# A change to a kernel

A Trainium2 kernel in Tile. Each change is traced through the code before it is run; then its result is given, and at the end why.

## The inputs

From the reference program:

~~~python
D_MODEL = 1024
BATCH = 1
SEQ = 256
DEPTH = 2
N_MIXERS = 2
N_A_LAYERS = (DEPTH + 1) // 2
N_B_LAYERS = DEPTH // 2
GLA_HEADS = 4
GLA_DK = (D_MODEL // 2) // GLA_HEADS
GLA_DV = D_MODEL // GLA_HEADS
GLA_GATE_RANK = 16
GLA_GATE_NORM = 16.0
GLA_CHUNK = 64
GLA_QK = GLA_HEADS * GLA_DK
GLA_V = GLA_HEADS * GLA_DV
GLA_IN = 2 * GLA_QK + 2 * GLA_V + 2 * GLA_GATE_RANK
DIFF_HEADS = 8
DIFF_DH = D_MODEL // DIFF_HEADS // 2
DIFF_QK = DIFF_HEADS * 2 * DIFF_DH
DIFF_V = DIFF_HEADS * 2 * DIFF_DH
DIFF_IN = 2 * DIFF_QK + DIFF_V
Q_BLOCK = 128
REL_BUCKETS = 32
REL_MAX_DIST = 128
D_FF = 2816
EPS = 1e-6
kernel_name = "hybrid_gla_diffattn_macaron_encoder"
_drawn_inputs = setup_inputs
def setup_inputs(seed: int = 0) -> dict:
    key = jax.random.key(seed)
    ks = jax.random.split(key, 16)
    f32 = jnp.float32
    nrm = lambda k, shape, s: jax.random.normal(k, shape, f32) * s
    return {
        "x": nrm(ks[0], (BATCH, SEQ, D_MODEL), 1.0),
        "norm_g": 1.0 + nrm(ks[1], (DEPTH, 3, D_MODEL), 0.02),
        "ffn_w_gu": nrm(ks[2], (DEPTH, 2, D_MODEL, 2 * D_FF), D_MODEL ** -0.5),
        "ffn_w_down": nrm(ks[3], (DEPTH, 2, D_FF, D_MODEL), D_FF ** -0.5),
        "gla_w_in": nrm(ks[4], (N_A_LAYERS, D_MODEL, GLA_IN), D_MODEL ** -0.5),
        "gla_w_gate2": nrm(ks[5], (N_A_LAYERS, 2, GLA_GATE_RANK, GLA_QK), GLA_GATE_RANK ** -0.5),
        "gla_b_gate": nrm(ks[6], (N_A_LAYERS, 2, GLA_QK), 0.1),
        "gla_o_norm_g": 1.0 + nrm(ks[7], (N_A_LAYERS, GLA_DV), 0.02),
        "gla_w_out": nrm(ks[8], (N_A_LAYERS, GLA_V, D_MODEL), GLA_V ** -0.5),
        "diff_w_in": nrm(ks[9], (N_B_LAYERS, D_MODEL, DIFF_IN), D_MODEL ** -0.5),
        "diff_qk_norm_g": 1.0 + nrm(ks[10], (N_B_LAYERS, 2, DIFF_DH), 0.02),
        "diff_lambda": nrm(ks[11], (N_B_LAYERS, 4, DIFF_DH), 0.1),
        "diff_subln_g": 1.0 + nrm(ks[12], (N_B_LAYERS, 2 * DIFF_DH), 0.02),
        "diff_w_out": nrm(ks[13], (N_B_LAYERS, DIFF_V, D_MODEL), DIFF_V ** -0.5),
        "rel_bias_table": nrm(ks[14], (REL_BUCKETS, DIFF_HEADS), 0.5),
    }
def setup_inputs(seed=0):
    import zlib
    import numpy as np
    out = dict(_drawn_inputs(seed))
    spreads = {}
    factors = {'gla_o_norm_g': 4.221, 'diff_qk_norm_g': 4.228, 'diff_subln_g': 6.63}
    for name, (base, spread) in spreads.items():
        noise = np.random.default_rng([zlib.crc32(name.encode()), seed]).standard_normal(out[name].shape)
        drawn = base * np.exp(spread * noise) if base else spread * noise
        out[name] = __import__('jax').numpy.asarray(drawn.astype(out[name].dtype))
    for name, factor in factors.items():
        out[name] = (out[name] * factor).astype(out[name].dtype)
    return out
~~~

## The kernel

This version passes the check below.

~~~python
import math
from contextlib import ExitStack
import numpy as np
import concourse.bass as bass
import concourse.tile as tile
from concourse import mybir
from concourse._compat import with_exitstack
F32 = mybir.dt.float32
FR = mybir.dt.float32r
I32 = mybir.dt.int32
AF = mybir.ActivationFunctionType
ALU = mybir.AluOpType
AX = mybir.AxisListType
P = 128
T = 256
D = 1024
KD = D // P
FF = 2816
NFB = FF // P
EPS = 1e-6
GH, DK, DV = 4, 128, 256
DH = 8
LAM_INIT = 0.8 - 0.6 * math.exp(-0.3)
LEVELS = (64, 32, 16, 8, 4, 2, 1)
CW = 256
N_STAGE = 3
N_W = 4
LOOK_DMA = 5
LOOK_SPLIT = 2
def weight_plan(w):
    plan = []
    def cols(a, start, width=CW):
        plan.append((a[:, start : start + width], KD, width))
    def ffn(i, j):
        gu, down = w["ffn_w_gu"][i, j], w["ffn_w_down"][i, j]
        for c in range(FF // CW):
            cols(gu, c * CW)
            cols(gu, FF + c * CW)
        for dc in range(D // CW):
            for k0 in range(0, NFB, KD):
                n = min(KD, NFB - k0)
                plan.append((down[k0 * P : (k0 + n) * P, dc * CW : (dc + 1) * CW], n, CW))
    ffn(0, 0)
    gla = w["gla_w_in"][0]
    cols(gla, gla.shape[1] - P, P)
    for c in (0, 2, 1, 3, 4, 5, 6, 7, 8, 9, 10, 11):
        cols(gla, c * CW)
    for c in range(4):
        cols(w["gla_w_out"][0], c * CW)
    ffn(0, 1)
    ffn(1, 0)
    for c in (0, 4, 1, 5, 2, 6, 3, 7, 8, 9, 10, 11):
        cols(w["diff_w_in"][0], c * CW)
    for c in range(4):
        cols(w["diff_w_out"][0], c * CW)
    ffn(1, 1)
    return plan
@with_exitstack
def trunk(ctx: ExitStack, tc: tile.TileContext, ins, out):
    nc = tc.nc
    mm = nc.tensor.matmul
    const = ctx.enter_context(tc.tile_pool(name="const", bufs=1))
    stage = ctx.enter_context(tc.tile_pool(name="stage", bufs=N_STAGE))
    wpool = ctx.enter_context(tc.tile_pool(name="wpool", bufs=N_W))
    xpool = ctx.enter_context(tc.tile_pool(name="xpool", bufs=1))
    ev = ctx.enter_context(tc.tile_pool(name="ev", bufs=2))
    small = ctx.enter_context(tc.tile_pool(name="small", bufs=2))
    psA = ctx.enter_context(tc.tile_pool(name="psA", bufs=6, space=bass.MemoryType.PSUM))
    psB = ctx.enter_context(tc.tile_pool(name="psB", bufs=2, space=bass.MemoryType.PSUM))
    dram = ctx.enter_context(tc.tile_pool(name="dram", bufs=1, space=bass.MemoryType.DRAM))
    plan = weight_plan(ins)
    staged, split = {}, {}
    state = {"dma": 0, "split": 0, "use": 0}
    def prefetch(n):
        while state["dma"] < min(len(plan), n + LOOK_DMA + 1):
            i = state["dma"]
            src, nk, width = plan[i]
            t = stage.tile([P, KD, CW], F32, tag="stage", name=f"stage{i}")
            nc.sync.dma_start(t[:, :nk, :width], src.rearrange("(k p) n -> p k n", p=P))
            staged[i] = t
            state["dma"] += 1
    def split_weights(n):
        while state["split"] < min(len(plan), n + LOOK_SPLIT + 1):
            i = state["split"]
            _, nk, width = plan[i]
            t = staged.pop(i)
            w = wpool.tile([P, KD, 2, CW], FR, tag="w", name=f"w{i}")
            step = 2 if i < 2 else 4
            for k0 in range(0, nk, step):
                ks = slice(k0, min(k0 + step, nk))
                nc.scalar.activation(w[:, ks, 0, :width], t[:, ks, :width], AF.Copy)
                nc.vector.tensor_tensor(
                    out=w[:, ks, 1, :width], in0=t[:, ks, :width],
                    in1=w[:, ks, 0, :width].bitcast(F32), op=ALU.subtract,
                )
            split[i] = w
            state["split"] += 1
    def next_weights():
        n = state["use"]
        state["use"] += 1
        prefetch(n)
        split_weights(n)
        return split.pop(n)
    def mm1(ps, w, ms, act, k, first, last):
        mm(ps, lhsT=w[:, k, 0, ms], rhs=act[:, k, 0, :], start=first, stop=False)
        mm(ps, lhsT=w[:, k, 0, ms], rhs=act[:, k, 1, :], start=False, stop=False)
        mm(ps, lhsT=w[:, k, 1, ms], rhs=act[:, k, 0, :], start=False, stop=last)
    def project1(w, act, name):
        ps = psA.tile([P, 2, T], F32, tag="A", name=name)
        for b in range(2):
            for k in range(KD):
                mm1(ps[:, b, :], w, slice(b * P, (b + 1) * P), act, k, k == 0, k == KD - 1)
        return ps
    def mm3(ps, w, ms, act, k, first, last, wk=None):
        wk = k if wk is None else wk
        mm(ps, lhsT=w[:, wk, 0, ms], rhs=act[:, k, :, :], start=first, stop=False)
        mm(ps[:, 0:T], lhsT=w[:, wk, 1, ms], rhs=act[:, k, 0, :], start=False, stop=last)
    def project(w, act, name):
        banks = []
        for b in range(2):
            ps = psA.tile([P, 512], F32, tag="A", name=f"{name}_{b}")
            for k in range(KD):
                mm3(ps, w, slice(b * P, (b + 1) * P), act, k, k == 0, k == KD - 1)
            banks.append(ps)
        return banks
    def project_tok(w, act, name):
        ps = psA.tile([P, 2, CW], F32, tag="A", name=name)
        for t in range(2):
            ts_ = slice(t * P, (t + 1) * P)
            for k in range(KD):
                mm(ps[:, t, :], lhsT=act[:, k, 0, ts_], rhs=w[:, k, 0, :], start=k == 0, stop=False)
                mm(ps[:, t, :], lhsT=act[:, k, 0, ts_], rhs=w[:, k, 1, :], start=False, stop=False)
                mm(ps[:, t, :], lhsT=act[:, k, 1, ts_], rhs=w[:, k, 0, :], start=False, stop=k == KD - 1)
        return ps
    def join(banks, out_t):
        h = ev.tile([P, 2, T], F32, tag="half", name="half")
        for b, ps in enumerate(banks):
            nc.scalar.copy(h[:, b, :], ps[:, T:512])
            nc.vector.tensor_tensor(out=out_t[:, b, :], in0=ps[:, 0:T], in1=h[:, b, :], op=ALU.add)
    def rsqrt(v, shape, name):
        y = small.tile(shape, F32, tag=f"rs_y{shape[1]}", name=f"{name}_y")
        t = small.tile(shape, F32, tag=f"rs_t{shape[1]}", name=f"{name}_t")
        nc.vector.tensor_scalar(out=t.bitcast(I32), in0=v.bitcast(I32), scalar1=1, scalar2=None, op0=ALU.logical_shift_right)
        nc.vector.tensor_scalar(out=y.bitcast(I32), in0=t.bitcast(I32), scalar1=-1.0, scalar2=float(0x5F3759DF), op0=ALU.mult, op1=ALU.add)
        for _ in range(3):
            nc.vector.scalar_tensor_tensor(out=t, in0=y, scalar=-0.5, in1=y, op0=ALU.mult, op1=ALU.mult)
            nc.vector.tensor_tensor(out=t, in0=t, in1=v, op=ALU.mult)
            nc.vector.scalar_tensor_tensor(out=y, in0=t, scalar=1.5, in1=y, op0=ALU.add, op1=ALU.mult)
        return y
    cst = const.tile([P, 2 * P + 8], F32, name="cst")
    warm = const.tile([P, 1], F32, name="warm")
    nc.vector.memset(warm, 0.0)
    nc.scalar.activation(warm, warm, AF.Silu)
    nc.scalar.dma_start(cst, ins["c_mats"])
    ident = cst[:, 0:P]
    tri = cst[:, P : 2 * P]
    inv_d, inv_dv, inv_dh2, sel64 = (cst[:, 2 * P + a : 2 * P + b] for a, b in ((0, 1), (1, 2), (2, 3), (4, 6)))
    NG = 48
    rows = const.tile([NG, P], F32, name="rows")
    nc.scalar.dma_start(rows, ins["norm_g"].rearrange("l s (k p) -> (l s k) p", p=P))
    par = const.tile([P, NG], F32, name="par")
    par2 = const.tile([P, 5], F32, name="par2")
    def load_params():
        rows2 = const.tile([5, P], F32, name="rows2")
        nc.sync.dma_start(rows2[0:2, :], ins["gla_o_norm_g"].rearrange("o (k p) -> (o k) p", p=P))
        nc.sync.dma_start(rows2[2:3, :], ins["diff_subln_g"])
        for i in range(2):
            for j in range(2):
                nc.sync.dma_start(rows2[3 + i : 4 + i, j * 64 : (j + 1) * 64], ins["diff_qk_norm_g"][0, i : i + 1, :])
        pst = psB.tile([P, 512], F32, tag="B", name="ps_rows2")
        nc.tensor.transpose(out=pst[:, 0:5], in_=rows2, identity=ident[0:5, 0:5])
        nc.scalar.copy(par2, pst[:, 0:5])
    x = xpool.tile([P, KD, T], F32, tag="x", name="x")
    class Norm:
        def __init__(self, idx):
            self.idx = idx
            self.x2 = xpool.tile([P, KD, 2, T], FR, tag="x2", name=f"x2_{idx}")
            self.acc = ev.tile([P, T], F32, tag="acc", name=f"acc{idx}")
        def block(self, d):
            self.split(d, x[:, d, :])
            self.square(d)
        def split(self, d, src):
            g = par[:, self.idx * KD + d : self.idx * KD + d + 1]
            nc.scalar.activation(self.x2[:, d, 0, :], src, AF.Copy, scale=g)
            nc.vector.scalar_tensor_tensor(
                out=self.x2[:, d, 1, :], in0=src, scalar=g,
                in1=self.x2[:, d, 0, :].bitcast(F32), op0=ALU.mult, op1=ALU.subtract,
            )
        def square(self, d):
            if d == 0:
                nc.scalar.activation(self.acc, x[:, d, :], AF.Square)
            else:
                sq = ev.tile([P, T], F32, tag="sq", name="sq")
                nc.scalar.activation(sq, x[:, d, :], AF.Square)
                nc.vector.tensor_tensor(out=self.acc, in0=self.acc, in1=sq, op=ALU.add)
        def finish(self):
            self.stats()
            self.spread()
        def stats(self):
            ps = psB.tile([P, 512], F32, tag="B", name=f"ps_ms{self.idx}")
            for t in range(2):
                mm(ps[:, t : t + 1], lhsT=self.acc[:, t * P : (t + 1) * P], rhs=inv_d, start=True, stop=True)
            self.var = small.tile([P, 2], F32, tag="var", name=f"var{self.idx}")
            nc.vector.tensor_scalar(out=self.var, in0=ps[:, 0:2], scalar1=EPS, scalar2=None, op0=ALU.add)
            self.r = rsqrt(self.var, [P, 2], f"r{self.idx}")
        def spread(self):
            ps = psB.tile([P, 512], F32, tag="B", name=f"ps_r{self.idx}")
            for t in range(2):
                mm(ps[:, t * P : (t + 1) * P], lhsT=self.r[:, t : t + 1].broadcast_to([P, P]), rhs=ident, start=True, stop=True)
            self.rb = ev.tile([P, 1, T], F32, tag="rb", name=f"rb{self.idx}")
            nc.scalar.copy(self.rb, ps[:, None, 0:T])
            self.rb2 = self.rb.broadcast_to([P, 2, T])
    def down(act, nk, coef, norm):
        for dc in range(D // CW):
            banks = [psA.tile([P, 512], F32, tag="A", name=f"ps_d{dc}_{b}") for b in range(2)]
            for k0 in range(0, nk, KD):
                w = next_weights()
                n = min(KD, nk - k0)
                for b in range(2):
                    for k in range(n):
                        mm3(banks[b], w, slice(b * P, (b + 1) * P), act, k0 + k, k0 + k == 0, k0 + k == nk - 1, wk=k)
            finish_block(banks, dc, coef, norm)
    def finish_block(banks, dc, coef, norm):
        for b, ps in enumerate(banks):
            d = 2 * dc + b
            for h in range(ps.shape[1] // T):
                nc.vector.scalar_tensor_tensor(
                    out=x[:, d, :], in0=ps[:, h * T : (h + 1) * T], scalar=coef,
                    in1=x[:, d, :], op0=ALU.mult, op1=ALU.add,
                )
            if norm is not None:
                norm.block(d)
        if norm is None:
            store(dc)
    def out_proj(act, norm, parts, late):
        held = []
        for dc in range(2):
            banks = [psA.tile([P, T], F32, tag="A", name=f"ps_w{dc}_{b}") for b in range(2)]
            held.append((banks, next_weights()))
        def slices(banks, w, ks):
            for b in range(2):
                for k in ks:
                    mm1(banks[b], w, slice(b * P, (b + 1) * P), act, k, k == 0, k == KD - 1)
        for n, ks in enumerate(parts):
            for dc in range(2):
                slices(*held[dc], ks)
                if n == len(parts) - 1:
                    finish_block(held[dc][0], dc, 1.0, norm)
            if n < len(late):
                late[n]()
        for dc in range(2, 4):
            ps = psA.tile([P, 2, T], F32, tag="A", name=f"ps_w{dc}")
            banks = [ps[:, b, :] for b in range(2)]
            slices(banks, next_weights(), range(KD))
            finish_block(banks, dc, 1.0, norm)
    def store(dc):
        ps = psB.tile([P, 512], F32, tag="B", name=f"ps_o{dc}")
        for t in range(2):
            for b in range(2):
                nc.tensor.transpose(
                    out=ps[:, t * T + b * P : t * T + (b + 1) * P],
                    in_=x[:, 2 * dc + b, t * P : (t + 1) * P], identity=ident,
                )
        o = ev.tile([P, 2, T], F32, tag="half", name="o_tm")
        nc.scalar.copy(o, ps.rearrange("p (t c) -> p t c", t=2))
        nc.sync.dma_start(out[0].rearrange("(t p) c -> p t c", p=P)[:, :, dc * CW : (dc + 1) * CW], o)
    def first_norm():
        n = Norm(0)
        with ExitStack() as xctx:
            xp = xctx.enter_context(tc.tile_pool(name="xin", bufs=1))
            x_tm = xp.tile([P, 2, D], F32, name="x_tm")
            for t in range(2):
                nc.sync.dma_start(x_tm[:, t, :], ins["x"][0, t * P : (t + 1) * P, :])
            prefetch(0)
            pst = psB.tile([P, 512], F32, tag="B", name="ps_rows")
            nc.tensor.transpose(out=pst[:, 0:NG], in_=rows, identity=ident[0:NG, 0:NG])
            nc.scalar.copy(par, pst[:, 0:NG])
            tiles = []
            for kp in range(KD // 2):
                tiles.append(psA.tile([P, 512], F32, tag="A", name=f"ps_x{kp}"))
            for t in range(2):
                for k in range(KD):
                    nc.tensor.transpose(
                        out=tiles[k // 2][:, (k % 2) * T + t * P : (k % 2) * T + (t + 1) * P],
                        in_=x_tm[:, t, k * P : (k + 1) * P], identity=ident,
                    )
            for k in range(KD):
                n.split(k, tiles[k // 2][:, (k % 2) * T : (k % 2 + 1) * T])
            split_weights(0 - LOOK_SPLIT)
            for kp in range(KD // 2):
                nc.vector.tensor_copy(x[:, 2 * kp : 2 * kp + 2, :], tiles[kp].rearrange("p (k t) -> p k t", k=2))
            for k in range(KD):
                n.square(k)
        return n
    def ffn(norm, nxt, first=False):
        with ExitStack() as fctx:
            fp = fctx.enter_context(tc.tile_pool(name="ffn", bufs=2))
            a2 = fp.tile([P, NFB, 2, T], FR, tag="a2", name="a2", bufs=1)
            for c in range(FF // CW):
                if first and c == 3:
                    load_params()
                    relative_bias()
                pg = project(next_weights(), norm.x2, f"ps_g{c}")
                if c == 0:
                    norm.finish()
                gate = fp.tile([P, 2, T], F32, tag="gate", name="gate")
                join(pg, gate)
                nc.vector.tensor_tensor(out=gate, in0=gate, in1=norm.rb2, op=ALU.mult)
                sg = fp.tile([P, 2, T], F32, tag="sg", name="sg")
                nc.scalar.activation(sg, gate, AF.Silu)
                nc.vector.tensor_tensor(out=sg, in0=sg, in1=norm.rb2, op=ALU.mult)
                pu = project(next_weights(), norm.x2, f"ps_u{c}")
                up = fp.tile([P, 2, T], F32, tag="up", name="up")
                join(pu, up)
                nc.vector.tensor_tensor(out=up, in0=up, in1=sg, op=ALU.mult)
                cs = slice(2 * c, 2 * c + 2)
                nc.scalar.activation(a2[:, cs, 0, :], up, AF.Copy)
                nc.vector.tensor_tensor(out=a2[:, cs, 1, :], in0=up, in1=a2[:, cs, 0, :].bitcast(F32), op=ALU.subtract)
            n2 = Norm(nxt) if nxt is not None else None
            down(a2, NFB, 0.5, n2)
        return n2
    def gla(norm, nxt):
        QK = KD // 2
        with ExitStack() as gctx:
            gp = gctx.enter_context(tc.tile_pool(name="gla", bufs=1))
            w2g = gp.tile([P, 2, GH * DK], F32, name="w2g")
            nc.gpsimd.memset(w2g[64:128], 0.0)
            for d in range(2):
                nc.sync.dma_start(w2g[96 + 16 * d : 112 + 16 * d, d, :], ins["gla_w_gate2"][0, d])
                nc.sync.dma_start(w2g[64:65, d, :], ins["gla_b_gate"][0, d : d + 1, :])
            masks = gp.tile([P, len(LEVELS), P], I32, name="masks")
            nc.sync.dma_start(masks, ins["c_masks"])
            qk = gp.tile([P, 2, 8, P], F32, name="qk")
            sd = gp.tile([P, 2, GH, P], F32, name="sd")
            sx = gp.tile([P, 2, GH, P], F32, name="sx")
            v_tm = gp.tile([P, 2, GH * DV], F32, name="v_tm")
            g_tm = gp.tile([P, 2, GH * DV], F32, name="g_tm")
            with tc.tile_pool(name="glb", bufs=2) as lp:
                lr = lp.tile([P, T], F32, tag="lr", name="lr", bufs=1)
                w = next_weights()
                ps = psB.tile([P, 512], F32, tag="B", name="ps_lr")
                for k in range(KD):
                    mm1(ps[:, 0:T], w, slice(0, P), norm.x2, k, k == 0, k == KD - 1)
                norm.stats()
                def qk_block(i):
                    is_k, hp = i % 2, i // 2
                    pq = project1(next_weights(), norm.x2, f"ps_qk{i}")
                    if i == 0:
                        norm.spread()
                    dst = qk[:, is_k, 4 * hp : 4 * hp + 4, :].rearrange("p (h t) c -> p h (t c)", t=2)
                    if is_k:
                        nc.vector.tensor_tensor(out=dst, in0=pq, in1=norm.rb2, op=ALU.mult)
                    else:
                        nc.vector.scalar_tensor_tensor(out=dst, in0=pq, scalar=DK ** -0.5, in1=norm.rb2, op0=ALU.mult, op1=ALU.mult)
                def v_block(c):
                    pv = project_tok(next_weights(), norm.x2, f"ps_v{c}")
                    for t in range(2):
                        nc.scalar.activation(v_tm[:, t, c * CW : (c + 1) * CW], pv[:, t, :], AF.Copy, scale=norm.r[:, t : t + 1])
                def g_block(c):
                    pg = project_tok(next_weights(), norm.x2, f"ps_gg{c}")
                    for t in range(2):
                        nc.scalar.activation(g_tm[:, t, c * CW : (c + 1) * CW], pg[:, t, :], AF.Copy, scale=norm.r[:, t : t + 1])
                qk_block(0)
                nc.gpsimd.memset(lr[64:96], 1.0)
                nc.vector.tensor_tensor(out=lr[96:128], in0=ps[96:128, 0:T], in1=norm.rb[96:128, 0, :], op=ALU.mult)
                qk_block(1)
                pre = [lp.tile([P, 8, P + 1], F32, tag="pre", name=f"pre{d}") for d in range(2)]
                la = lp.tile([P, 4, 512], F32, tag="la", name="la", bufs=1)
                z = []
                for j in range(4):
                    t, d = divmod(j, 2)
                    ps = psA.tile([P, 512], F32, tag="A", name=f"ps_z{t}_{d}")
                    mm(ps, lhsT=lr[64:128, t * P : (t + 1) * P], rhs=w2g[64:128, d, :], start=True, stop=True)
                    z.append(ps)
                    nc.scalar.activation(la[:, j, :], ps, AF.Abs)
                nc.scalar.activation(la, la, AF.Exp, scale=-1.0)
                nc.scalar.activation(la, la, AF.Ln, bias=1.0)
                for j in range(4):
                    nc.vector.scalar_tensor_tensor(out=la[:, j, :], in0=z[j], scalar=0.0, in1=la[:, j, :], op0=ALU.min, op1=ALU.subtract)
                qk_block(2)
                qk_block(3)
                for gh in range(2):
                    for d in range(2):
                        if gh == 0:
                            nc.gpsimd.memset(pre[d][:, :, 0:1], 0.0)
                        ps = psA.tile([P, 4, P], F32, tag="A", name=f"ps_p{d}_{gh}")
                        for g in range(4):
                            hh = 2 * gh + g // 2
                            mm(ps[:, g, :], lhsT=la[:, 2 * (g % 2) + d, hh * P : (hh + 1) * P], rhs=tri, start=True, stop=True)
                        nc.scalar.copy(pre[d][:, 4 * gh : 4 * gh + 4, 1 : P + 1], ps)
                def scores(pairs, name, cross=False):
                    banks = []
                    for t in range(2):
                        ps = psA.tile([P, GH, P], F32, tag="A", name=f"{name}_{t}")
                        for hh in range(GH):
                            (q, k), b = pairs[hh // 2], hh % 2
                            mm(ps[:, hh, :], lhsT=k[:, 2 * b + t, :],
                               rhs=q[:, 2 * b + (1 - t if cross else t), :], start=True, stop=True)
                        banks.append(ps)
                    return banks
                def decayed(level, hp):
                    gs = slice(4 * hp, 4 * hp + 4)
                    pf, pb = pre[0][:, gs], pre[1][:, gs]
                    a = lp.tile([P, 2, 4, P], F32, tag="arg", name=f"arg{level}_{hp}")
                    if level == P:
                        av = a.rearrange("p q (h t) c -> p q h t c", t=2)
                        f4, b4 = (z.rearrange("p (h t) c -> p h t c", t=2) for z in (pf, pb))
                        bm = b4[:, :, 0, P : P + 1].broadcast_to([P, 2, P])
                        fm = f4[:, :, 0, P : P + 1].broadcast_to([P, 2, P])
                        nc.vector.tensor_tensor(out=av[:, 0, :, 0, :], in0=bm, in1=b4[:, :, 0, 0:P], op=ALU.subtract)
                        nc.vector.tensor_tensor(out=av[:, 1, :, 0, :], in0=fm, in1=f4[:, :, 0, 1 : P + 1], op=ALU.subtract)
                        nc.scalar.activation(av[:, :, :, 0, :], av[:, :, :, 0, :], AF.Exp)
                        nc.scalar.activation(av[:, 0, :, 1, :], f4[:, :, 1, 1 : P + 1], AF.Exp)
                        nc.scalar.activation(av[:, 1, :, 1, :], b4[:, :, 1, 0:P], AF.Exp)
                    else:
                        s, n = level, P // (2 * level)
                        def v4(z):
                            return z.rearrange("p g (n w) -> p g n w", w=2 * s)
                        f0, f1, b0 = v4(pf[:, :, 0:P]), v4(pf[:, :, 1 : P + 1]), v4(pb[:, :, 0:P])
                        fm = f0[:, :, :, s : s + 1].broadcast_to([P, 4, n, s])
                        bm = b0[:, :, :, s : s + 1].broadcast_to([P, 4, n, s])
                        aq, ak = v4(a[:, 0]), v4(a[:, 1])
                        lo, hi = slice(0, s), slice(s, 2 * s)
                        subs = [(aq[:, :, :, hi], f1[:, :, :, hi], fm), (aq[:, :, :, lo], bm, b0[:, :, :, lo])]
                        if s > 1:
                            subs += [(ak[:, :, :, lo], fm, f1[:, :, :, lo]), (ak[:, :, :, hi], b0[:, :, :, hi], bm)]
                        for o, i0, i1 in subs:
                            nc.vector.tensor_tensor(out=o, in0=i0, in1=i1, op=ALU.subtract)
                        n = 1 if s == 1 else 2
                        nc.scalar.activation(a[:, 0:n], a[:, 0:n], AF.Exp)
                    m = lp.tile([P, 2, 4, P], F32, tag="qkd", name=f"qkd{level}_{hp}")
                    if level == 1:
                        nc.vector.tensor_tensor(out=m[:, 0], in0=a[:, 0], in1=qk[:, 0, gs], op=ALU.mult)
                        return m[:, 0], qk[:, 1, gs]
                    nc.vector.tensor_tensor(out=m, in0=a, in1=qk[:, :, gs], op=ALU.mult)
                    return m[:, 0], m[:, 1]
                fill = [lambda c=c: v_block(c) for c in range(4)] + [lambda c=c: g_block(c) for c in range(4)]
                ps = scores([(qk[:, 0, gs], qk[:, 1, gs]) for gs in (slice(0, 4), slice(4, 8))], "ps_s0")
                for t in range(2):
                    nc.scalar.copy(sd[:, t], ps[t])
                for li, s in enumerate(LEVELS):
                    ms = [decayed(s, hp) for hp in range(2)]
                    if len(fill) > 1:
                        fill.pop(0)()
                    ps = scores(ms, f"ps_s{s}")
                    for t in range(2):
                        nc.vector.copy_predicated(sd[:, t], masks[:, li : li + 1, :].broadcast_to([P, GH, P]), ps[t])
                ps = scores([decayed(P, hp) for hp in range(2)], "ps_sx", cross=True)
                for t in range(2):
                    nc.scalar.copy(sx[:, t], ps[t])
                g_last = fill.pop(0)
                assert not fill
            with tc.tile_pool(name="glc", bufs=2) as op_:
                o2 = op_.tile([P, KD, 2, T], FR, name="o2", bufs=1)
                o = op_.tile([P, GH, 2, T], F32, name="o", bufs=1)
                held, tot = {}, {}
                def attend(hp):
                    tot[hp] = small.tile([P, 4], F32, tag="otot", name="otot")
                    for b in range(2):
                        hh = 2 * hp + b
                        ps = held[hh] = psA.tile([P, 2, DV], F32, tag="A", name=f"ps_av{hh}")
                        vs = slice(hh * DV, (hh + 1) * DV)
                        for it in range(2):
                            mm(ps[:, it, :], lhsT=sd[:, it, hh, :], rhs=v_tm[:, it, vs], start=True, stop=False)
                            mm(ps[:, it, :], lhsT=sx[:, 1 - it, hh, :], rhs=v_tm[:, 1 - it, vs], start=False, stop=True)
                        for it in range(2):
                            sq = op_.tile([P, DV], F32, tag="osq", name="osq")
                            nc.scalar.activation(sq, ps[:, it, :], AF.Square, accum_out=tot[hp][:, 2 * b + it : 2 * b + it + 1])
                def gate(hp):
                    gs = g_tm[:, :, 2 * hp * DV : 2 * (hp + 1) * DV]
                    nc.scalar.activation(gs, gs, AF.Silu)
                def normalize(hp):
                    var = small.tile([P, 4], F32, tag="ovar", name="ovar")
                    nc.vector.tensor_scalar(out=var, in0=tot[hp], scalar1=1.0 / DV, scalar2=EPS, op0=ALU.mult, op1=ALU.add)
                    ro = rsqrt(var, [P, 4], "ro")
                    for b in range(2):
                        hh = 2 * hp + b
                        for t in range(2):
                            nc.vector.scalar_tensor_tensor(
                                out=o[:, hh, t, :], in0=held[hh][:, t, :], scalar=ro[:, 2 * b + t : 2 * b + t + 1],
                                in1=g_tm[:, t, hh * DV : (hh + 1) * DV], op0=ALU.mult, op1=ALU.mult,
                            )
                        ps = psB.tile([P, 2, T], F32, tag="B", name=f"ps_oT{hh}")
                        for v in range(2):
                            for t in range(2):
                                nc.tensor.transpose(out=ps[:, v, t * P : (t + 1) * P], in_=o[:, hh, t, v * P : (v + 1) * P], identity=ident)
                        for v in range(2):
                            og = par2[:, v : v + 1]
                            nc.scalar.activation(o2[:, 2 * hh + v, 0, :], ps[:, v, :], AF.Copy, scale=og)
                            nc.vector.scalar_tensor_tensor(
                                out=o2[:, 2 * hh + v, 1, :], in0=ps[:, v, :], scalar=og,
                                in1=o2[:, 2 * hh + v, 0, :].bitcast(F32), op0=ALU.mult, op1=ALU.subtract,
                            )
                gate(0)
                attend(0)
                g_last()
                normalize(0)
                gate(1)
                attend(1)
                n2 = Norm(nxt)
                out_proj(o2, n2, [range(0, 4), range(4, 8)], [lambda: normalize(1)])
        return n2
    frel_d = dram.tile([DH, 2 * T - 1], F32, name="frel_d")
    def relative_bias():
        with tc.tile_pool(name="rel", bufs=1) as rp:
            tab = rp.tile([32, DH], F32, name="tab")
            nc.scalar.dma_start(tab, ins["rel_bias_table"])
            oh = rp.tile([32, 512], F32, name="oh")
            nc.scalar.dma_start(oh, ins["c_buckets"])
            ps = psB.tile([P, 512], F32, tag="B", name="ps_rel")
            mm(ps[0:DH, :], lhsT=tab, rhs=oh, start=True, stop=True)
            f = rp.tile([DH, 512], F32, name="f")
            nc.scalar.copy(f, ps[0:DH, :])
            nc.scalar.dma_start(frel_d, f[:, 0 : 2 * T - 1])
    def diff(norm, nxt):
        with ExitStack() as octx:
            dp = octx.enter_context(tc.tile_pool(name="dif", bufs=1))
            lamv = dp.tile([P, 4, 64], F32, name="lamv")
            nc.sync.dma_start(lamv, ins["diff_lambda"][0].rearrange("a b -> (a b)").partition_broadcast(P))
            lp_ = small.tile([P, 2, 64], F32, tag="lamp", name="lamp", bufs=1)
            lam4 = lamv.rearrange("p (a b) d -> p a b d", b=2)
            nc.vector.tensor_tensor(out=lp_, in0=lam4[:, :, 0, :], in1=lam4[:, :, 1, :], op=ALU.mult)
            le = small.tile([P, 2], F32, tag="lame", name="lame", bufs=1)
            nc.vector.tensor_reduce(out=le, in_=lp_, axis=AX.X, op=ALU.add)
            nc.scalar.activation(le, le, AF.Exp)
            nlam = small.tile([P, 1], F32, tag="nlam", name="nlam", bufs=1)
            nc.vector.tensor_tensor(out=nlam, in0=le[:, 1:2], in1=le[:, 0:1], op=ALU.subtract)
            nc.vector.tensor_scalar(out=nlam, in0=nlam, scalar1=-LAM_INIT, scalar2=None, op0=ALU.add)
            gqk = small.tile([P, 1], F32, tag="gqk", name="gqk", bufs=1)
            nc.vector.scalar_tensor_tensor(out=gqk, in0=par2[:, 3:4], scalar=0.125, in1=par2[:, 4:5], op0=ALU.mult, op1=ALU.mult)
            gsub = small.tile([P, 1], F32, tag="gsub", name="gsub", bufs=1)
            nc.vector.tensor_scalar(out=gsub, in0=par2[:, 2:3], scalar1=1.0 - LAM_INIT, scalar2=None, op0=ALU.mult)
            evx = small.tile([P, 2], F32, tag="evx", name="evx", bufs=1)
            o2 = dp.tile([P, KD, 2, T], FR, name="do2")
            d2 = octx.enter_context(tc.tile_pool(name="dif2", bufs=2))
            raw, tot, qkx, qkn, bias, sc, v_tm, dT = {}, {}, {}, {}, {}, {}, {}, {}
            def qk_block(hp, i):
                pq = raw[hp, i] = project_tok(next_weights(), norm.x2, f"ps_dqk{hp}_{i}")
                if hp == 0 and i == 0:
                    norm.stats()
                    nc.vector.tensor_scalar(out=evx, in0=norm.var, scalar1=EPS, scalar2=None, op0=ALU.mult)
                if i == 0:
                    tot[hp] = small.tile([P, 2, 2, 4], F32, tag="dtot", name=f"dtot{hp}")
                sq = d2.tile([P, 2, CW], F32, tag="dsq", name="dsq", bufs=3)
                nc.scalar.activation(sq, pq, AF.Square)
                nc.vector.tensor_reduce(out=tot[hp][:, i], in_=sq.rearrange("p t (g d) -> p t g d", d=64), axis=AX.X, op=ALU.add)
            def qk_stats(hp):
                bias[hp] = d2.tile([P, 2, 2, T], F32, tag="bias", name=f"bias{hp}")
                for qt in range(2):
                    src = bass.AP(frel_d.tensor, frel_d.offset + 2 * hp * (2 * T - 1) + P * qt, [[1, P], [2 * T - 1, 2], [1, T]])
                    nc.sync.dma_start(bias[hp][:, qt], src)
                for t in range(2):
                    nc.vector.tensor_scalar(out=tot[hp][:, :, t, :], in0=tot[hp][:, :, t, :], scalar1=1.0 / 64, scalar2=evx[:, t : t + 1], op0=ALU.mult, op1=ALU.add)
                r = rsqrt(tot[hp].rearrange("p i t g -> p (i t g)"), [P, 16], "dr").rearrange("p (i t g) -> p i t g", i=2, t=2)
                qkx[hp] = d2.tile([P, 2, 2, CW], F32, tag="qkx", name=f"qkx{hp}")
                for i in range(2):
                    v4 = [z.rearrange("p t (g d) -> p t g d", d=64) for z in (qkx[hp][:, i], raw.pop((hp, i)))]
                    nc.vector.tensor_tensor(out=v4[0], in0=v4[1], in1=r[:, i, :, :, None].broadcast_to([P, 2, 4, 64]), op=ALU.mult)
            def qk_norm(hp):
                qkn[hp] = d2.tile([P, 2, 2, T], F32, tag="qkn", name=f"qkn{hp}")
                for i in range(2):
                    ps = psB.tile([P, 2, T], F32, tag="B", name=f"ps_f{hp}_{i}")
                    for b in range(2):
                        for t in range(2):
                            nc.tensor.transpose(out=ps[:, b, t * P : (t + 1) * P], in_=qkx[hp][:, i, t, b * P : (b + 1) * P], identity=ident)
                    if i == 0:
                        nc.scalar.copy(qkn[hp][:, 0, :, ::-1], ps)
                    else:
                        nc.scalar.activation(qkn[hp][:, 1], ps, AF.Copy, scale=gqk)
            def softmax(hp, b):
                hd = 2 * hp + b
                ps = [psA.tile([P, 512], F32, tag="A", name=f"ps_sc{hd}_{c}") for c in range(2)]
                for qt in range(2):
                    for c in range(2):
                        rs = slice(64 * c, 64 * c + 64)
                        mm(ps[c][:, qt * T : (qt + 1) * T], lhsT=qkn[hp][rs, 0, b, qt * P : (qt + 1) * P], rhs=qkn[hp][rs, 1, b, :], start=True, stop=True)
                s = sc[hd] = d2.tile([P, 2, 2, T], F32, tag="s", name=f"s{hd}")
                mx = small.tile([P, 4], F32, tag="mx", name="mx")
                sm = small.tile([P, 4], F32, tag="sm", name="sm")
                for c in range(2):
                    for qt in range(2):
                        nc.vector.tensor_tensor_reduce(
                            out=s[:, c, qt, :], in0=ps[c][:, qt * T : (qt + 1) * T], in1=bias[hp][:, qt, b, :], scale=1.0,
                            scalar=-3.0e38, op0=ALU.add, op1=ALU.max, accum_out=mx[:, 2 * c + qt : 2 * c + qt + 1],
                        )
                nc.vector.tensor_scalar(out=mx, in0=mx, scalar1=-1.0, scalar2=None, op0=ALU.mult)
                for c in range(2):
                    for qt in range(2):
                        j = 2 * c + qt
                        nc.scalar.activation(s[:, c, qt, :], s[:, c, qt, :], AF.Exp, bias=mx[:, j : j + 1], accum_out=sm[:, j : j + 1])
                nc.vector.reciprocal(out=sm, in_=sm)
                nc.vector.tensor_scalar(out=sm[:, 2:4], in0=sm[:, 2:4], scalar1=nlam, scalar2=None, op0=ALU.mult)
                for qt in range(2):
                    nc.vector.tensor_scalar(out=s[:, 0, qt, :], in0=s[:, 0, qt, :], scalar1=sm[:, qt : qt + 1], scalar2=None, op0=ALU.mult)
                    nc.vector.scalar_tensor_tensor(out=s[:, 0, qt, :], in0=s[:, 1, qt, :], scalar=sm[:, 2 + qt : 3 + qt], in1=s[:, 0, qt, :], op0=ALU.mult, op1=ALU.add)
            def flip(hp):
                dT[hp] = d2.tile([P, 2, 2, T], F32, tag="dT", name=f"dT{hp}", bufs=3)
                for b in range(2):
                    hd = 2 * hp + b
                    s = sc.pop(hd)
                    pT = psB.tile([P, 512], F32, tag="B", name=f"ps_T{hd}")
                    for kt in range(2):
                        for qt in range(2):
                            nc.tensor.transpose(out=pT[:, kt * T + qt * P : kt * T + (qt + 1) * P], in_=s[:, 0, qt, kt * P : (kt + 1) * P], identity=ident)
                    nc.scalar.copy(dT[hp][:, b], pT.rearrange("p (k q) -> p k q", k=2))
            def v_block(c):
                pv = project_tok(next_weights(), norm.x2, f"ps_dv{c}")
                v_tm[c] = d2.tile([P, 2, CW], F32, tag="v", name="dv_tm")
                for t in range(2):
                    nc.scalar.activation(v_tm[c][:, t, :], pv[:, t, :], AF.Copy, scale=norm.r[:, t : t + 1])
            def attend(c):
                po = psA.tile([P, 2, 2, P], F32, tag="A", name=f"ps_do{c}")
                dtot = small.tile([P, 4], F32, tag="dotot", name="dotot")
                for b in range(2):
                    for qt in range(2):
                        for kt in range(2):
                            mm(po[:, b, qt, :], lhsT=dT[c][:, b, kt, qt * P : (qt + 1) * P], rhs=v_tm[c][:, kt, b * P : (b + 1) * P], start=kt == 0, stop=kt == 1)
                for b in range(2):
                    for qt in range(2):
                        sq = d2.tile([P, P], F32, tag="dosq", name="dosq")
                        nc.scalar.activation(sq, po[:, b, qt, :], AF.Square, accum_out=dtot[:, 2 * b + qt : 2 * b + qt + 1])
                nc.vector.tensor_scalar(out=dtot, in0=dtot, scalar1=1.0 / P, scalar2=EPS, op0=ALU.mult, op1=ALU.add)
                ro = rsqrt(dtot, [P, 4], "dro")
                o = d2.tile([P, 4, P], F32, tag="dsq", name="do", bufs=3)
                nc.vector.tensor_tensor(out=o, in0=po.rearrange("p b q d -> p (b q) d"), in1=ro[:, :, None].broadcast_to([P, 4, P]), op=ALU.mult)
                ps = psB.tile([P, 2, T], F32, tag="B", name=f"ps_doT{c}")
                for b in range(2):
                    for qt in range(2):
                        nc.tensor.transpose(out=ps[:, b, qt * P : (qt + 1) * P], in_=o[:, 2 * b + qt, :], identity=ident)
                hs = slice(2 * c, 2 * c + 2)
                nc.scalar.activation(o2[:, hs, 0, ::-1], ps, AF.Copy, scale=gsub)
                nc.vector.scalar_tensor_tensor(
                    out=o2[:, hs, 1, ::-1], in0=ps, scalar=gsub, in1=o2[:, hs, 0, ::-1].bitcast(F32),
                    op0=ALU.mult, op1=ALU.subtract,
                )
            qk_block(0, 0)
            qk_block(0, 1)
            qk_block(1, 0)
            qk_stats(0)
            for hp in range(4):
                if hp < 3:
                    qk_block(hp + 1, 1)
                else:
                    v_block(1)
                qk_norm(hp)
                if hp > 0:
                    flip(hp - 1)
                softmax(hp, 0)
                if hp < 2:
                    qk_block(hp + 2, 0)
                elif hp == 2:
                    v_block(0)
                else:
                    attend(0)
                    v_block(2)
                softmax(hp, 1)
                if hp < 3:
                    qk_stats(hp + 1)
            attend(1)
            v_block(3)
            flip(3)
            attend(2)
            n2 = Norm(nxt)
            out_proj(o2, n2, [range(0, 4), range(4, 6), range(6, 8)], [lambda: attend(3)])
        return n2
    norm = first_norm()
    norm = ffn(norm, 1, first=True)
    norm = gla(norm, 2)
    norm = ffn(norm, 3)
    norm = ffn(norm, 4)
    norm = diff(norm, 5)
    ffn(norm, None)
def constants():
    i = np.arange(P)
    mats = np.zeros((P, 2 * P + 8), np.float32)
    mats[:, 0:P] = np.eye(P)
    mats[:, P : 2 * P] = (i[:, None] <= i[None, :]) / 16.0
    mats[:, 2 * P + 0] = 1.0 / D
    mats[:, 2 * P + 1] = 1.0 / DV
    mats[:, 2 * P + 2] = 1.0 / P
    mats[:64, 2 * P + 4] = 1.0 / 64
    mats[64:, 2 * P + 5] = 1.0 / 64
    xor = i[:, None] ^ i[None, :]
    masks = np.stack([(xor >= s) & (xor < 2 * s) for s in LEVELS], 1).astype(np.int32)
    rel = np.arange(-(T - 1), T)
    n = np.abs(rel)
    nf = np.maximum(n, 1).astype(np.float32)
    large = 8 + (np.log(nf / np.float32(8)) / np.float32(math.log(16)) * np.float32(8)).astype(np.int32)
    bucket = (rel > 0) * 16 + np.where(n < 8, n, np.minimum(large, 15))
    onehot = np.zeros((32, 512), np.float32)
    onehot[bucket, np.arange(2 * T - 1)] = 1.0
    return {"c_mats": mats, "c_masks": masks, "c_buckets": onehot}
_INS = [
    "x", "norm_g", "ffn_w_gu", "ffn_w_down", "gla_w_in", "gla_w_gate2", "gla_b_gate", "gla_o_norm_g",
    "gla_w_out", "diff_w_in", "diff_qk_norm_g", "diff_lambda", "diff_subln_g", "diff_w_out", "rel_bias_table",
]
def kernel(**inputs):
    import concourse.bacc as bacc
    from concourse.bass_utils import run_bass_kernel_spmd
    nc = bacc.Bacc("TRN2", target_bir_lowering=False, num_devices=1)
    host = {n: np.ascontiguousarray(inputs[n]) for n in _INS}
    host.update(constants())
    arrays, aps = {}, {}
    for name, a in host.items():
        arrays[f"in_{name}_dram"] = a
        aps[name] = nc.dram_tensor(f"in_{name}_dram", a.shape, mybir.dt.from_np(a.dtype), kind="ExternalInput").ap()
    out = nc.dram_tensor("out_0_dram", (1, T, D), F32, kind="ExternalOutput").ap()
    with tile.TileContext(nc) as tc:
        trunk(tc, aps, out)
    r = run_bass_kernel_spmd(nc, [arrays], core_ids=[0])
    return r.results[0]["out_0_dram"]
~~~

## The check

Each version is built for the chip and then run in the instruction-level simulator with its race detector on. The run must end, and the outputs must be finite and agree with the reference within bounds. A version can fail by a data race, a semaphore race, a deadlock, NaN or inf, wrong values, a read of memory that it has not written, or a refusal by the build. The simulator fills memory that was never written with NaN and refuses most reads of bytes that still belong to an earlier tile. Tile gives a tile its slot at its first write; tiles of one tag take their slots in the order in which the code first writes them, while other ready work may be reordered; a deadlock over slots is found when the kernel is built.

## Change 1, to the kernel above

~~~diff
--- before.py
+++ after.py
@@ -24,9 +24,9 @@
 LEVELS = (64, 32, 16, 8, 4, 2, 1)
 CW = 256
 N_STAGE = 3
-N_W = 4
+N_W = 5
 LOOK_DMA = 5
-LOOK_SPLIT = 2
+LOOK_SPLIT = 3
 def weight_plan(w):
     plan = []
     def cols(a, start, width=CW):
@@ -105,9 +105,11 @@
         mm(ps, lhsT=w[:, k, 0, ms], rhs=act[:, k, 0, :], start=first, stop=False)
         mm(ps, lhsT=w[:, k, 0, ms], rhs=act[:, k, 1, :], start=False, stop=False)
         mm(ps, lhsT=w[:, k, 1, ms], rhs=act[:, k, 0, :], start=False, stop=last)
-    def project1(w, act, name):
+    def project1(w, act, name, between=None):
         ps = psA.tile([P, 2, T], F32, tag="A", name=name)
         for b in range(2):
+            if b and between is not None:
+                between()
             for k in range(KD):
                 mm1(ps[:, b, :], w, slice(b * P, (b + 1) * P), act, k, k == 0, k == KD - 1)
         return ps
@@ -332,9 +334,8 @@
             nc.sync.dma_start(masks, ins["c_masks"])
             qk = gp.tile([P, 2, 8, P], F32, name="qk")
             sd = gp.tile([P, 2, GH, P], F32, name="sd")
-            sx = gp.tile([P, 2, GH, P], F32, name="sx")
             v_tm = gp.tile([P, 2, GH * DV], F32, name="v_tm")
-            g_tm = gp.tile([P, 2, GH * DV], F32, name="g_tm")
+            la = gp.tile([P, 4, 512], F32, tag="g", name="la")
             with tc.tile_pool(name="glb", bufs=2) as lp:
                 lr = lp.tile([P, T], F32, tag="lr", name="lr", bufs=1)
                 w = next_weights()
@@ -342,9 +343,9 @@
                 for k in range(KD):
                     mm1(ps[:, 0:T], w, slice(0, P), norm.x2, k, k == 0, k == KD - 1)
                 norm.stats()
-                def qk_block(i):
+                def qk_block(i, between=None):
                     is_k, hp = i % 2, i // 2
-                    pq = project1(next_weights(), norm.x2, f"ps_qk{i}")
+                    pq = project1(next_weights(), norm.x2, f"ps_qk{i}", between)
                     if i == 0:
                         norm.spread()
                     dst = qk[:, is_k, 4 * hp : 4 * hp + 4, :].rearrange("p (h t) c -> p h (t c)", t=2)
@@ -363,19 +364,19 @@
                 qk_block(0)
                 nc.gpsimd.memset(lr[64:96], 1.0)
                 nc.vector.tensor_tensor(out=lr[96:128], in0=ps[96:128, 0:T], in1=norm.rb[96:128, 0, :], op=ALU.mult)
-                qk_block(1)
                 pre = [lp.tile([P, 8, P + 1], F32, tag="pre", name=f"pre{d}") for d in range(2)]
-                la = lp.tile([P, 4, 512], F32, tag="la", name="la", bufs=1)
                 z = []
+                def gate_logits():
+                    for j in range(4):
+                        t, d = divmod(j, 2)
+                        ps = psA.tile([P, 512], F32, tag="A", name=f"ps_z{t}_{d}")
+                        mm(ps, lhsT=lr[64:128, t * P : (t + 1) * P], rhs=w2g[64:128, d, :], start=True, stop=True)
+                        z.append(ps)
+                        nc.scalar.activation(la[:, j, :], ps, AF.Abs)
+                qk_block(1, gate_logits)
+                nc.scalar.activation(la, la, AF.Exp, scale=-1.0)
                 for j in range(4):
-                    t, d = divmod(j, 2)
-                    ps = psA.tile([P, 512], F32, tag="A", name=f"ps_z{t}_{d}")
-                    mm(ps, lhsT=lr[64:128, t * P : (t + 1) * P], rhs=w2g[64:128, d, :], start=True, stop=True)
-                    z.append(ps)
-                    nc.scalar.activation(la[:, j, :], ps, AF.Abs)
-                nc.scalar.activation(la, la, AF.Exp, scale=-1.0)
-                nc.scalar.activation(la, la, AF.Ln, bias=1.0)
-                for j in range(4):
+                    nc.scalar.activation(la[:, j, :], la[:, j, :], AF.Ln, bias=1.0)
                     nc.vector.scalar_tensor_tensor(out=la[:, j, :], in0=z[j], scalar=0.0, in1=la[:, j, :], op0=ALU.min, op1=ALU.subtract)
                 qk_block(2)
                 qk_block(3)
@@ -434,6 +435,7 @@
                         return m[:, 0], qk[:, 1, gs]
                     nc.vector.tensor_tensor(out=m, in0=a, in1=qk[:, :, gs], op=ALU.mult)
                     return m[:, 0], m[:, 1]
+                g_tm = gp.tile([P, 2, GH * DV], F32, tag="g", name="g_tm")
                 fill = [lambda c=c: v_block(c) for c in range(4)] + [lambda c=c: g_block(c) for c in range(4)]
                 ps = scores([(qk[:, 0, gs], qk[:, 1, gs]) for gs in (slice(0, 4), slice(4, 8))], "ps_s0")
                 for t in range(2):
@@ -447,7 +449,8 @@
                         nc.vector.copy_predicated(sd[:, t], masks[:, li : li + 1, :].broadcast_to([P, GH, P]), ps[t])
                 ps = scores([decayed(P, hp) for hp in range(2)], "ps_sx", cross=True)
                 for t in range(2):
-                    nc.scalar.copy(sx[:, t], ps[t])
+                    sx = gp.tile([P, 2, GH, P], F32, name="sx")
+                nc.scalar.copy(sx[:, t], ps[t])
                 g_last = fill.pop(0)
                 assert not fill
             with tc.tile_pool(name="glc", bufs=2) as op_:
@@ -541,7 +544,7 @@
                     nc.vector.tensor_scalar(out=evx, in0=norm.var, scalar1=EPS, scalar2=None, op0=ALU.mult)
                 if i == 0:
                     tot[hp] = small.tile([P, 2, 2, 4], F32, tag="dtot", name=f"dtot{hp}")
-                sq = d2.tile([P, 2, CW], F32, tag="dsq", name="dsq", bufs=3)
+                sq = d2.tile([P, 2, CW], F32, tag="dsq", name="dsq")
                 nc.scalar.activation(sq, pq, AF.Square)
                 nc.vector.tensor_reduce(out=tot[hp][:, i], in_=sq.rearrange("p t (g d) -> p t g d", d=64), axis=AX.X, op=ALU.add)
             def qk_stats(hp):
@@ -594,7 +597,7 @@
                     nc.vector.tensor_scalar(out=s[:, 0, qt, :], in0=s[:, 0, qt, :], scalar1=sm[:, qt : qt + 1], scalar2=None, op0=ALU.mult)
                     nc.vector.scalar_tensor_tensor(out=s[:, 0, qt, :], in0=s[:, 1, qt, :], scalar=sm[:, 2 + qt : 3 + qt], in1=s[:, 0, qt, :], op0=ALU.mult, op1=ALU.add)
             def flip(hp):
-                dT[hp] = d2.tile([P, 2, 2, T], F32, tag="dT", name=f"dT{hp}", bufs=3)
+                dT[hp] = d2.tile([P, 2, 2, T], F32, tag="dT", name=f"dT{hp}")
                 for b in range(2):
                     hd = 2 * hp + b
                     s = sc.pop(hd)
@@ -617,11 +620,11 @@
                             mm(po[:, b, qt, :], lhsT=dT[c][:, b, kt, qt * P : (qt + 1) * P], rhs=v_tm[c][:, kt, b * P : (b + 1) * P], start=kt == 0, stop=kt == 1)
                 for b in range(2):
                     for qt in range(2):
-                        sq = d2.tile([P, P], F32, tag="dosq", name="dosq")
+                        sq = d2.tile([P, P], F32, tag="dosq", name="dosq", bufs=1)
                         nc.scalar.activation(sq, po[:, b, qt, :], AF.Square, accum_out=dtot[:, 2 * b + qt : 2 * b + qt + 1])
                 nc.vector.tensor_scalar(out=dtot, in0=dtot, scalar1=1.0 / P, scalar2=EPS, op0=ALU.mult, op1=ALU.add)
                 ro = rsqrt(dtot, [P, 4], "dro")
-                o = d2.tile([P, 4, P], F32, tag="dsq", name="do", bufs=3)
+                o = d2.tile([P, 4, P], F32, tag="dsq", name="do")
                 nc.vector.tensor_tensor(out=o, in0=po.rearrange("p b q d -> p (b q) d"), in1=ro[:, :, None].broadcast_to([P, 4, P]), op=ALU.mult)
                 ps = psB.tile([P, 2, T], F32, tag="B", name=f"ps_doT{c}")
                 for b in range(2):
@@ -643,6 +646,8 @@
                 else:
                     v_block(1)
                 qk_norm(hp)
+                if hp == 3:
+                    attend(0)
                 if hp > 0:
                     flip(hp - 1)
                 softmax(hp, 0)
@@ -651,7 +656,6 @@
                 elif hp == 2:
                     v_block(0)
                 else:
-                    attend(0)
                     v_block(2)
                 softmax(hp, 1)
                 if hp < 3:
~~~

### Trace

1. Inventory, in the diff's order.
 - `N_W` 4→5 and `LOOK_SPLIT` 2→3: tag `w` gains a 16 KiB slot and weights are split one use earlier.
 - `project1` and `qk_block` take a `between` callback, run before the second half (`b == 1`).
 - `la` moves from pool `glb` to pool `gla`, tag `g`; `g_tm` is created later under the same tag (bufs=1).
 - `gate_logits` runs inside `qk_block(1)`; `Ln` is issued per `j`.
 - `sx` is now created inside `for t in range(2):`, and the copy into it is dedented out of the loop.
 - In diff: `dsq` and `dT` go 3→2 slots, `dosq` 2→1, and `attend(0)` moves before `flip(2)`.

2. Weight slots: can five hold the look-ahead? At use n, `split_weights(n)` splits up to n+3, so n..n+3 is four tiles. In `out_proj` two are held: after the second call n..n+4 are live, five tiles. The third call splits n+5, whose slot comes from w n, and all the matmuls on it were issued by `slices(*held[0], ks)` earlier in the code. Five slots suffice.

3. Stage slots: `prefetch(n)` issues up to n+5 while n+2 was split at use n-1. Outstanding are n+3, n+4, n+5, which is three, equal to `N_STAGE`. At the start, `split_weights(0 - LOOK_SPLIT)` gives limit -3+3+1 = 1, so still weight 0 only. Loads 3 to 5 wait for splits of 0 to 2; those splits need only stages 0 to 2 and free `w` slots. No cycle.

4. Space, bytes per partition. stage 24576, wpool 81920, x 8192, x2 16384, ev 10240, const about 2336, small about 1696: 145344. FFN adds a2 45056 and three tags 12288, with `rel` 4128: 206816. GLA: w2g 4096, masks 3584, qk 8192, sd 4096, sx 4096, v_tm 8192, tag `g` 8192 make 40448; `glb` adds lr 1024, pre 8256, arg 8192, qkd 8192, giving 211456. With `glc` (16384+8192+2048 = 26624) instead it is 212416. Diff: 17408 plus dsq 4096, dT 8192, bias 8192, qkx 8192, qkn 8192, s 8192, v 4096, dosq 512 gives 212416 too. The Trainium skill's SBUF page puts usable space at about 208 KiB, 212992 bytes. All fit by this sum, narrowly.

5. PSUM in `qk_block(1, gate_logits)`: does interleaving exhaust tag A? First writes are ps_qk1, then four z banks: five of six slots. ps_qk1's second half then needs no new slot. `z` is released by the `min`/`subtract` instructions, which depend on `Abs`, `Exp`, `Ln` only. ps_qk1's first half writes its bank before the z matmuls, and its second half has its own `start` at k = 0. The Trainium skill's PSUM page says a start clears the bits of the whole bank on the quadrants written, but b = 0 has already finished its sums; only bits, not data, are cleared. The result stands. `lr[64:96]` and `lr[96:128]` are both written in the code before `qk_block(1)`, and `w2g` before that.

6. `la` and `g_tm` share one slot. `la` is last read by the prefix matmuls into `ps_p{d}_{gh}`. `g_tm` is first written by `g_block(0)`, the fifth `fill.pop(0)()`, after all of them. Nothing reading `la` needs `g_tm`, and `Ln` per slice covers j = 0..3, the whole tile. The closures `g_block`, `gate`, `normalize` look `g_tm` up only once it is bound.

7. `sx`. The new lines are `for t in range(2):` / `sx = gp.tile([P, 2, GH, P], F32, name="sx")`, then outside it `nc.scalar.copy(sx[:, t], ps[t])`. Trip t=0 makes a tile and writes nothing. Trip t=1 makes another tile and rebinds `sx`. After the loop t is 1, so one copy runs: `sx[:, 1]` from `ps[1]`. Is `sx[:, 0]` written anywhere else? The only other mention of `sx` is in `attend`, a read. So columns 0..511 of each partition's 1024 floats in that tile are never written.

8. Who reads them? In `attend(0)`, hh=0: it=0 uses `lhsT=sx[:, 1 - it, hh, :]` = `sx[:, 1]`, written. it=1 uses `sx[:, 0, 0, :]`, unwritten, as the stationary operand of the second matmul into `ps[:, 1, :]`. The same repeats for hh=1..3. Those bytes either were never written and hold NaN, or lie over what an earlier pool (for example the FFN's `a2`) left, which the simulator refuses. Both are a read of bytes the tile never wrote. No order of the schedule supplies them.

9. Does something stop earlier? The discarded first `sx` has no write, so it takes no slot and cannot block the second. `ps_sx_0` is written and never copied; its release depends on its matmuls alone, so tag A keeps moving. No wait depends on the missing copy.

10. Diff section. At hp=3, `attend(0)` needs `dT[0]` (flip(0) at hp=1) and `v_tm[0]` (v_block(0) at hp=2): both exist. It frees a `dT` slot before `flip(2)`, the third tile of two slots. `flip(3)` follows `attend(1)`. `v_block(2)` follows `attend(0)`, `v_block(3)` follows `attend(1)`. With two `dsq` slots, each `sq` is consumed by the next `tensor_reduce` and each `o` by its transposes. `dosq` with one slot merely serializes.

11. Weighing: the weight ring, bank use, shared `g` slot and diff reordering close, and space fits narrowly by the sum. The certain fault is step 8: half of `sx` is read unwritten in the GLA cross term, before the diff layer is reached. The forecast is a failure as a read of unwritten or stale memory.

Verdict before the run: it reads memory that it has not written, or goes out of bounds (chance of passing: 2 in 100).

### Result

The version read memory that it had not written, or went out of bounds.

~~~text
RuntimeError: Attempt to read data for sbuf tensor sx_2852 (id: 241) accessed memory that's potentially conflicting with
  - a2_190 (line 300, id: 29)
~~~

## Trying a fix

Steps 7 and 8 found this fault. The message's sx_2852 is the second tile made in the loop, of which only `sx[:, 1]` is written, and a2_190 is the FFN's `a2`, whose old bytes lie under the unwritten half. A repair has to create `sx` once and copy both banks into it.

~~~diff
--- before.py
+++ after.py
@@ -449,7 +449,7 @@
                         nc.vector.copy_predicated(sd[:, t], masks[:, li : li + 1, :].broadcast_to([P, GH, P]), ps[t])
                 ps = scores([decayed(P, hp) for hp in range(2)], "ps_sx", cross=True)
+                sx = gp.tile([P, 2, GH, P], F32, name="sx")
                 for t in range(2):
-                    sx = gp.tile([P, 2, GH, P], F32, name="sx")
-                nc.scalar.copy(sx[:, t], ps[t])
+                    nc.scalar.copy(sx[:, t], ps[t])
                 g_last = fill.pop(0)
                 assert not fill
~~~

One tile now receives `ps[0]` and `ps[1]` before `attend` reads either half, so no byte of `sx` stays unwritten. The tile keeps its size and single slot, hence the sum of 212416 bytes against about 208 KiB does not move. The build already got past allocation. What remains is a fault that the stopped run hid, for example in the diff layer; the traced order there closes, so a pass is likely. Chance of passing: 92 in 100.

The patched version passed the check.

The run bears out the forecast: with one tile and both banks copied, the fault is cured and the check passes, though the patched version was not run on a chip. The patch adds no order beyond the two copies and gives up no part of the change, since `sx` is still created late, just before its first use. The printed code shows no other place with this slip. The hidden diff-layer fault that the forecast allowed for did not appear.

## Why change 1 failed

Every part of a tile that a matmul operand indexes needs a write in that same tile before the read. The rule comes from the code, where `lhsT=sx[:, 1 - it, hh, :]` takes both halves, and from the refusal by the simulator. Before the change, one `sx` made at the top of `gla` and a copy inside the loop kept it.

A chip would be harmed: by the code, the cross term of the second token half would take leftover bytes as its stationary operand, giving wrong output. This is not run.

The trace in hindsight. The forecast of the trace was right, and steps 7 and 8 decided it. Step 8 left open whether the bytes held NaN or an earlier tile's data; the message settles it as the tile that step gave as its example. Recounting the sums of step 4 gives the same 211456 and 212416 bytes, and the five weight slots of step 2 recount too. The patched version keeps the weight ring, the shared tag `g` and the diff reordering, so its pass agrees with steps 2 to 6 and 10 in the simulator.

To carry over. When an edit moves a tile's creation into or next to a loop, run each trip by hand and check which statements remain in the body. Then match every index that a later reader uses, here `1 - it`, to a write of that index.
